# A change to a kernel

A Trainium2 kernel in raw Bass for eight cores. Each change is traced through the code before it is run; then its result is given, and at the end why.

## The inputs

From the reference program:

~~~python
D_MODEL = 1024
BATCH = 1
SEQ = 512
DEPTH = 1
MEM_LEN = 256
MLA_HEADS = 8
MLA_Q_RANK = 256
MLA_KV_RANK = 128
MLA_NOPE = 64
MLA_ROPE = 32
MLA_V = 64
ROPE_THETA = 10000.0
SB_HEADS = 8
SB_HEAD_DIM = 64
X_HEADS = 4
X_HEAD_DIM = 128
D_FF = -(-8 * D_MODEL // (3 * 256)) * 256
Q_BLOCK = 128
EPS = 1e-6
SB_WIDTH = SB_HEADS * SB_HEAD_DIM
IN_SPLITS = (MLA_Q_RANK, MLA_KV_RANK, MLA_ROPE, SB_WIDTH, SB_WIDTH, SB_WIDTH, D_MODEL, D_MODEL)
D_IN = MLA_Q_RANK + MLA_KV_RANK + MLA_ROPE + 3 * SB_WIDTH + 2 * D_MODEL
kernel_name = "hybrid_mla_stickbreaking_gated_block"
_drawn_inputs = setup_inputs
def setup_inputs(seed: int = 0) -> dict:
    key = jax.random.key(seed)
    ks = jax.random.split(key, 24)
    def w(k, shape, fan_in):
        return jax.random.normal(k, shape, jnp.float32) * (fan_in ** -0.5)
    def gain(k, shape):
        return 1.0 + 0.01 * jax.random.normal(k, shape, jnp.float32)
    L = DEPTH
    return {
        "x": jax.random.normal(ks[0], (BATCH, SEQ, D_MODEL), jnp.float32),
        "mem": jax.random.normal(ks[1], (BATCH, MEM_LEN, D_MODEL), jnp.float32),
        "positions": jnp.broadcast_to(jnp.arange(SEQ, dtype=jnp.int32)[None, :], (BATCH, SEQ)),
        "g_mix": gain(ks[2], (L, D_MODEL)),
        "w_in": w(ks[3], (L, D_MODEL, D_IN), D_MODEL),
        "b_gate": 0.01 * jax.random.normal(ks[4], (L, 2, D_MODEL), jnp.float32),
        "g_q_lat": gain(ks[5], (L, MLA_Q_RANK)),
        "w_uq": w(ks[6], (L, MLA_Q_RANK, MLA_HEADS * (MLA_NOPE + MLA_ROPE)), MLA_Q_RANK),
        "g_kv_lat": gain(ks[7], (L, MLA_KV_RANK)),
        "w_ukv": w(ks[8], (L, MLA_KV_RANK, MLA_HEADS * (MLA_NOPE + MLA_V)), MLA_KV_RANK),
        "w_a_proj": w(ks[9], (L, MLA_HEADS * MLA_V, D_MODEL), MLA_HEADS * MLA_V),
        "w_b_proj": w(ks[10], (L, SB_WIDTH, D_MODEL), SB_WIDTH),
        "w_o": w(ks[11], (L, D_MODEL, D_MODEL), D_MODEL),
        "g_x": gain(ks[12], (L, D_MODEL)),
        "g_mem": gain(ks[13], (L, D_MODEL)),
        "w_xq": w(ks[14], (L, D_MODEL, X_HEADS * X_HEAD_DIM), D_MODEL),
        "w_xkv": w(ks[15], (L, D_MODEL, 2 * X_HEADS * X_HEAD_DIM), D_MODEL),
        "w_xo": w(ks[16], (L, X_HEADS * X_HEAD_DIM, D_MODEL), X_HEADS * X_HEAD_DIM),
        "g_ffn": gain(ks[17], (L, D_MODEL)),
        "w_gate": w(ks[18], (L, D_MODEL, D_FF), D_MODEL),
        "w_up": w(ks[19], (L, D_MODEL, D_FF), D_MODEL),
        "w_down": w(ks[20], (L, D_FF, D_MODEL), D_FF),
        "g_final": gain(ks[21], (D_MODEL,)),
    }
def setup_inputs(seed=0):
    import zlib
    import numpy as np
    out = dict(_drawn_inputs(seed))
    spreads = {}
    factors = {'g_mix': 8.0,
     'b_gate': 8.0,
     'g_q_lat': 8.0,
     'g_kv_lat': 8.0,
     'g_x': 8.0,
     'g_mem': 8.0,
     'g_ffn': 8.0,
     'g_final': 5.482}
    for name, (base, spread) in spreads.items():
        noise = np.random.default_rng([zlib.crc32(name.encode()), seed]).standard_normal(out[name].shape)
        drawn = base * np.exp(spread * noise) if base else spread * noise
        out[name] = __import__('jax').numpy.asarray(drawn.astype(out[name].dtype))
    for name, factor in factors.items():
        out[name] = (out[name] * factor).astype(out[name].dtype)
    return out
~~~

## The kernel

This version passes the check below. Parts that the changes do not touch are left out, as marked.

~~~python
from contextlib import ExitStack
import concourse.bass as bass
import numpy as np
from concourse import mybir
from concourse.alu_op_type import AluOpType as ALU
F32 = mybir.dt.float32
F32R = mybir.dt.float32r
I32 = mybir.dt.int32
ACT = mybir.ActivationFunctionType
AX_X = mybir.AxisListType.X
CORES = 8
P = 128
S = 512
OWN = S // CORES
D = 1024
KD = D // P
NT = S // P
MEM = 256
NH, NOPE, ROPE, DV = 8, 64, 32, 64
QK = NOPE + ROPE
QR, KVR = 256, 128
SBD = 64
PAIRS = NH // 2
XH, XD = 4, 128
FF = 2816
FB = 512
NFB = -(-FF // FB)
FN = [min(FB, FF - b * FB) for b in range(NFB)]
EPS = 1e-6
MLA_SCALE = QK ** -0.5
SB_SCALE = SBD ** -0.5
X_SCALE = XD ** -0.5
NEG = -1.0e30
HALF_PI = float(np.pi / 2)
KB = 1024
C_CQ, C_CKV, C_SBQ = 0, QR, QR + KVR + ROPE
C_SBK, C_SBV = C_SBQ + 512, C_SBQ + 1024
C_G = C_SBV + 512
VC = (KVR + ROPE + 512) // 2
VREST = VC - KVR - ROPE
R_MIX, R_X, R_MEM, R_FFN, R_FINAL, R_BIAS, R_Q = 0, 8, 16, 24, 32, 40, 56
R_FREQ, R_QI, R_KI, R_POS, R_QROW, R_KROW, R_KV, R_END = 58, 90, 91, 95, 100, 164, 676, 804
UNITS = ([("va", 4 * VC)] * 2 + [("cq", KD * QR)] + [("gate", 2048)] * 2 + [("vb", 4 * VC)] + [("gate", 2048)] * 2 + [("vb", 4 * VC)]
# ... lines 44 to 46 left out
(U_CQ, U_SBQ, U_UQ, U_SBK, U_XK, U_XV, U_A, U_B, U_WO, U_XK2, U_XQ, U_XV2, U_XO, U_F, U_DN, U_END) = (
    2, 9, 11, 12, 18, 19, 20, 22, 24, 28, 29, 31, 32, 34, 56, 67)
U_G = (3, 4, 6, 7, 14, 15, 16, 17)
OFFS = [0]
for _name, _cols in UNITS:
    OFFS.append(OFFS[-1] + P * _cols)
SPLIT = (0, 1, 5, 8, 12, 13, U_XK, U_XV, U_XK2, U_XV2)
PIECES = 4
WARM = 18
X_CHUNKS = ((0, 1), (1, 2), (2, 4), (4, 6), (6, 8))
X_CHUNK = [c for c, (k0, k1) in enumerate(X_CHUNKS) for _ in range(k0, k1)]
V_PIECES = (((0, 1), (1, 2), (2, 4)), ((0, 2), (2, 4)))
HI_SLOT = [n % 2 if SPLIT[n] < U_XK else 0 for n in range(len(SPLIT))]
RING, S_X, S_M, S_H, S_SCORES, S_EARLY, S_MORE, SLOTS = 7, 7, 8, 9, 10, 12, 14, 18
CYCLE = [4, 5, 6, 10, 11, 0, 12, 13, 1, 2, 3, 14, 15, 16, 17]
SLOT = [u % S_H for u in range(U_XK)] + list(range(S_M)) + [S_H, 10, 11, 0, 12, 13, 1, 2, 3, 14, 15, 16, 17]
SLOT += [CYCLE[n % len(CYCLE)] for n in range(U_END - len(SLOT))]
TURN = [SLOT[:u + 1].count(SLOT[u]) for u in range(U_END)]
def build(nc, x, xo, mem, small, ukv, stream, out):
    with ExitStack() as ctx:
        arena0 = 16512
        at = [arena0]
        def sb_at(name, shape, dt, off):
            size = int(np.prod(shape[1:])) * 4
            assert off + size <= 229344, (name, off, size)
            return nc.alloc_sbuf_tensor_at(name, shape, dt, offset=off)
        def sb(name, shape, dt=F32):
            off = at[0]
            at[0] += (int(np.prod(shape[1:])) * 4 + 31) // 32 * 32
            return sb_at(name, shape, dt, off)
        def region(size):
            off = at[0]
            at[0] += size
            return off
        def sem(name):
            return ctx.enter_context(nc.semaphore(name))
        par = sb("par", [P, R_END])
        pos_f = sb("pos_f", [P, NT + 1])
        ang, turns, sin_t, cos_t = (sb(n, [P, NT + 1, ROPE]) for n in ("ang", "turns", "sin_t", "cos_t"))
        ident, ones, neg_tri, neg_ones = (sb(n, [P, P]) for n in ("ident", "ones", "neg_tri", "neg_ones"))
        consts = sb("consts", [P, 4])
        eps_c, half_pi_c, one_c = consts[:, 0:1], consts[:, 1:2], consts[:, 2:3]
        rs_own, rs_q, rs_x, rs_xs, rs_f = (sb(n, [P, 1]) for n in ("rs_own", "rs_q", "rs_x", "rs_xs", "rs_f"))
        rs_tok, rs_z, ss_c, rs_c = (sb(n, [P, NT]) for n in ("rs_tok", "rs_z", "ss_c", "rs_c"))
        stat = sb("stat", [P, 16])
        stat_x = sb("stat_x", [P, 16])
        xo_t = sb("xo_t", [P, KD, OWN])
        slot_x = at[0]
        x2_t, x3_t, x4_t, h_x = (sb(n, [P, KD, OWN]) for n in ("x2_t", "x3_t", "x4_t", "h_x"))
        slot_m = at[0]
# ... lines 97 to 101 left out
        y_t = sb_at("y_t", [P, KD, OWN], F32, at[0])
        h_own = sb("h_own", [P, KD, OWN])
        cq_sum, cq_t, sq_q = (sb(n, [P, 2, OWN]) for n in ("cq_sum", "cq_t", "sq_q"))
        oa_t, ob_t = sb("oa_t", [P, PAIRS, OWN]), sb("ob_t", [P, PAIRS, OWN])
        xp = sb_at("xp", [P, 2, MEM], F32, at[0])
        sig = sb("sig", [P, 16, OWN])
        xp_t = sb("xp_t", [P, 4, P])
        sq_sum = sb("sq_sum", [P, OWN])
        rs_end = sb("rs_end", [P, OWN])
        act_row = [sb(f"act_row{n}", [P, S]) for n in range(2)]
        dve_row = [sb(f"dve_row{n}", [P, S]) for n in range(3)]
        rope_tmp = sb("rope_tmp", [P, 256])
        c0 = at[0]
        mask_mla = sb("mask_mla", [P, S])
        c_raw = sb("c_raw", [P, NT, KVR + ROPE])
        kr_tmp, kr_one, kr = sb("kr_tmp", [P, NT, ROPE]), sb("kr_one", [P, NT, ROPE]), sb("kr", [P, NT, PAIRS, ROPE])
        cn_t, kr_t, q_abs = (sb(n, [P, S]) for n in ("cn_t", "kr_t", "q_abs"))
        q_rope = sb("q_rope", [P, 2, OWN])
        q_diag = sb("q_diag", [P, PAIRS, P])
        at[0] = max(at[0], c0 + 16 * KB)
        mask_sb = sb("mask_sb", [P, NT, OWN])
        cn = sb("cn", [P, NT, KVR])
        sbq_diag = sb("sbq_diag", [P, PAIRS, P])
        w_kv = sb("w_kv", [P, 1024])
        c1 = at[0]
        a0 = region(32 * KB)
        x_t, h_lo = sb_at("x_t", [P, KD, S], F32, a0), sb_at("h_lo", [P, KD, S], F32R, a0)
        h_hi = sb_at("h_hi", [P, KD, S], F32R, a0 + 16 * KB)
        probs, p_t, stick, sp = (sb_at(n, [P, NT, S], F32, a0 + 8 * KB * i) for i, n in enumerate(("probs", "p_t", "stick", "sp")))
        sp_after = [sb_at(f"sp_after{n}", [P, S], F32, a0 + 8 * KB + 2 * KB * n) for n in range(2)]
        o_lat = sb_at("o_lat", [P, S], F32, a0 + 12 * KB)
        xk, xv = sb_at("xk", [P, XH, MEM], F32, a0), sb_at("xv", [P, 2, S], F32, a0 + 4 * KB)
        b0 = region(16 * KB)
        x_sq = sb_at("x_sq", [P, KD, S], F32, b0)
        sbk, sbv = sb_at("sbk", [P, PAIRS, S], F32, b0), sb_at("sbv", [P, NT, S], F32, b0 + 8 * KB)
        h0 = region(16 * KB)
        w_hi = [sb_at(f"w_hi{s}", [P, 2048], F32R, h0 + 8 * KB * s) for s in range(2)]
        mem_hi = sb_at("mem_hi", [P, KD, MEM], F32R, h0 + 8 * KB)
        f_t = sb_at("f_t", [P, FF // P, OWN], F32, h0 + 8 * KB)
        f_s = [sb_at(f"f_s{n}", [P, 4, OWN], F32, h0 + 14 * KB + KB * n) for n in range(2)]
# ... lines 142 to 157 left out
        ps = [ctx.enter_context(nc.psum_tensor(f"ps{b}", [P, S], F32)) for b in range(8)]
# ... lines 159 to 163 left out
        pool_const, masks_ok, zero_ok, memsq_ok, pool_step = map(sem, ("pool_const", "masks_ok", "zero_ok", "memsq_ok", "pool_step"))
        dve_step, act_step = sem("dve_step"), sem("act_step")
        unit_done, stat_mm, rs_ok = sem("unit_done"), sem("stat_mm"), sem("rs_ok")
# ... lines 167 to 169 left out
        c_raw_ok, sbv_a_ok, sbv_b_ok, cn_ok, kr_ok, rs_z_ok = map(sem, ("c_raw_ok", "sbv_a_ok", "sbv_b_ok", "cn_ok", "kr_ok", "rs_z_ok"))
# ... lines 171 to 174 left out
            sem, ("kt_mm", "cn_t_ok", "kr_t_ok", "sbk_mm", "sbk_ok", "q_abs_mm", "q_abs_ok"))
        sbq_row_ok, sbq_mm, sbq_ok = map(sem, ("sbq_row_ok", "sbq_mm", "sbq_ok"))
        s_mm, s_min_ok, e_ok, p_ok, p_t_mm, pt_act_ok, pt_dve_ok = map(
            sem, ("s_mm", "s_min_ok", "e_ok", "p_ok", "p_t_mm", "pt_act_ok", "pt_dve_ok"))
        o_lat_mm, o_lat_ok, uv_mm, oa_ok = map(sem, ("o_lat_mm", "o_lat_ok", "uv_mm", "oa_ok"))
        g_row_ok, g_mm, g_bias_ok, g_exp_ok, sig_ok = map(sem, ("g_row_ok", "g_mm", "g_bias_ok", "g_exp_ok", "sig_ok"))
        z_mm, z_ok, l_ok, sp_ok, sums_ok, w_mm, a_ok, pvb_mm, ob_ok = map(
            sem, ("z_mm", "z_ok", "l_ok", "sp_ok", "sums_ok", "w_mm", "a_ok", "pvb_mm", "ob_ok"))
        mem_stat, mn_ok, mem_hi_ok, mem_lo_ok, xv_ok, xk_ok = map(sem, ("mem_stat", "mn_ok", "mem_hi_ok", "mem_lo_ok", "xv_ok", "xk_ok"))
        row_ok, comb_mm = sem("row_ok"), sem("comb_mm")
        m_a_ok, m_ok, x2_ok, h_x_ok, sq2_ok = map(sem, ("m_a_ok", "m_ok", "x2_ok", "h_x_ok", "sq2_ok"))
        xq_row_ok, xq_mm, xq_ok, xs_mm, xmax_ok, xe_ok, xp_ok, xt_mm, xp_t_ok, xpv_mm, xout_ok = map(
            sem, ("xq_row_ok", "xq_mm", "xq_ok", "xs_mm", "xmax_ok", "xe_ok", "xp_ok", "xt_mm", "xp_t_ok", "xpv_mm", "xout_ok"))
        x3_ok, h_f_ok, sq3_ok = map(sem, ("x3_ok", "h_f_ok", "sq3_ok"))
        f_row_ok, f_mm, f_exp_ok, f_ok = map(sem, ("f_row_ok", "f_mm", "f_exp_ok", "f_ok"))
        x4_ok, sq4_ok, end_mm, y_ok = map(sem, ("x4_ok", "sq4_ok", "end_mm", "y_ok"))
        def fl(ap):
            return ap.bitcast(F32)
        def cut(b, n, a=0):
            return ps[b][:, a:a + n * OWN].rearrange("p (k n) -> p k n", k=n)
        def halves_of(b, n, r=slice(0, P)):
            return ps[b][r, 0:n * P].rearrange("p (k i n) -> p k n i", k=n, i=2)
        def gate_up(b):
            return ps[3 + b % 2][:, 0:2 * FN[b] * OWN // P].rearrange("p (k i n) -> p k i n", i=2, n=OWN)
        def half_of(h):
            return slice(h // 2 * OWN, (h // 2 + 1) * OWN)
        def gain(row, n):
            return par[:, row:row + n].unsqueeze(2).to_broadcast([P, n, OWN])
        def tok(t):
            return slice(t * P, (t + 1) * P)
        class Steps:
            def __init__(self, eng, s):
                self.eng, self.sem, self.n = eng, s, 0
            def link(self, ins):
                ins.then_inc(self.sem, 1)
                self.n += 1
                self.eng.wait_ge(self.sem, self.n)
        def arrived(eng, u):
            eng.wait_ge(raw_in[SLOT[u]], 16 * TURN[u])
        def split_count(s, piece=0):
            return s * PIECES + piece + 1 if s < 2 else 2 * PIECES + s - 1
        block = ctx.enter_context(nc.Block())
        @block.sync
        def _(sp_q):
            def unit(u):
                if SLOT[u] in SLOT[:u]:
                    sp_q.wait_ge(unit_done, max(v for v in range(u) if SLOT[v] == SLOT[u]) + 1)
                elif SLOT[u] >= S_MORE:
                    sp_q.wait_ge(pvb_mm, 1)
# ... lines 224 to 232 left out
            def x_chunk(c):
                k0, k1 = X_CHUNKS[c]
                sp_q.dma_start(x_t[:, k0:k1, :], x[P * k0 * S:P * k1 * S].rearrange("(p k n) -> p k n", p=P, n=S)).then_inc(x_in[c], 16)
            def va_piece(s, p):
                k0, k1 = V_PIECES[s][p]
                done = va_in[s][p] if p < len(va_in[s]) else raw_in[s]
                sp_q.dma_start(w_raw[s][:, k0 * VC:k1 * VC],
                               stream[OFFS[s] + P * k0 * VC:OFFS[s] + P * k1 * VC].rearrange("(p c) -> p c", p=P)).then_inc(done, 16)
# ... lines 241 to 262 left out
        def _(pe):
            def three(acc, l_hi, l_lo, r_hi, r_lo, start, stop):
                pe.matmul(acc, l_hi, r_hi, start=start, stop=False)
                pe.matmul(acc, l_hi, r_lo, start=False, stop=False)
                return pe.matmul(acc, l_lo, r_hi, start=False, stop=stop)
            def by_depth(u, acts, bank, n, k_first=0, kts=4, start=True, stop=True):
                arrived(pe, u)
                w = w_raw[SLOT[u]]
                for kk in range(kts):
                    half = slice(kk % 2 * OWN, (kk % 2 + 1) * OWN)
                    last = pe.matmul(ps[bank][half, 0:n], acts[:, k_first + kk, :], w[:, kk * n:(kk + 1) * n],
                                     start=start and kk < 2, stop=stop and kk >= kts - 2)
                last.then_inc(unit_done, 1)
            def pair(u, acts, bank):
                by_depth(u, acts, bank, S, 0, 4, True, False)
                by_depth(u + 1, acts, bank, S, 4, 4, False, True)
            def by_columns(u, acts, bank, k_first, start, stop, n=S):
                arrived(pe, u)
                w = w_raw[SLOT[u]]
                kts = 2048 // (2 * n)
                for kk in range(kts):
                    for i in range(2):
                        c = (2 * kk + i) * n
                        last = pe.matmul(ps[bank][i * OWN:(i + 1) * OWN, 0:n], acts[:, k_first + kk, :], w[:, c:c + n],
                                         start=start and kk == 0, stop=stop and kk == kts - 1)
                last.then_inc(unit_done, 1)
            def row_sums(bank, n):
                pe.wait_ge(sq_sum_ok, n)
                for half in range(2):
                    last = pe.matmul(ps[bank][half * OWN:(half + 1) * OWN, 0:1], sq_sum[:, :], ones[:, 0:1], start=True, stop=True)
                last.then_inc(stat_mm, 1)
            def statistic(bank, c, squares, n):
                for half in range(2):
                    for k in range(n):
                        last = pe.matmul(ps[bank][half * OWN:(half + 1) * OWN, c:c + 1], squares[:, k, :], ones[:, 0:1],
                                         start=k == 0, stop=k == n - 1)
                last.then_inc(stat_mm, 1)
            def flip(bank, row, n):
                for k in range(n):
                    last = pe.transpose(ps[bank][:, tok(k)], row[:, tok(k)], ident[:, :])
                return last
# ... lines 304 to 345 left out
            def mem_keys(s, bank):
                u = SPLIT[s]
                pe.wait_ge(lo_ok, split_count(s))
                for h in range(2):
                    for k in range(KD):
                        c = slice((h * KD + k) * P, (h * KD + k + 1) * P)
                        last = three(ps[bank][:, h * MEM:(h + 1) * MEM], w_hi[HI_SLOT[s]][:, c], w_lo[SLOT[u]][:, c],
                                     mem_hi[:, k, :], mem_lo[:, k, :], k == 0, k == KD - 1)
                last.then_inc(unit_done, 1)
            def mem_values(s, bank):
                u = SPLIT[s]
                pe.wait_ge(lo_ok, split_count(s))
                for t in range(2):
                    for k in range(KD):
                        c = slice(k * 256, (k + 1) * 256)
                        last = three(ps[bank][:, t * 256:(t + 1) * 256], mem_hi[:, k, tok(t)], mem_lo[:, k, tok(t)],
                                     w_hi[HI_SLOT[s]][:, c], w_lo[SLOT[u]][:, c], k == 0, k == KD - 1)
                last.then_inc(unit_done, 1)
# ... lines 364 to 383 left out
            def sb_keys(u, s, m, bank):
                pe.wait_ge(lo_ok, split_count(s))
                for k in range(KD):
                    c = slice((m * KD + k) * P, (m * KD + k + 1) * P)
                    last = three(ps[bank][:, :], w_hi[HI_SLOT[s]][:, c], w_lo[SLOT[u]][:, c], h_hi[:, k, :], h_lo[:, k, :],
                                 k == 0, k == KD - 1)
                last.then_inc(unit_done if m else sbk_mm, 1)
# ... lines 391 to 413 left out
            pe.wait_ge(cn_t_ok, 1)
            pe.wait_ge(rs_ok, 5)
            for i in range(PAIRS):
                if i >= 2:
                    pe.wait_ge(sbk_ok, i - 1)
                pe.matmul(ps[i][:, :], q_abs[:, tok(i)], cn_t[:, :], start=True, stop=False)
            for i in range(PAIRS):
                r = slice(i * ROPE, (i + 1) * ROPE)
                pe.matmul(ps[i][:, :], q_rope[r, :, :], kr_t[r, :], start=False, stop=True).then_inc(s_mm, 1)
            for j in range(4):
                by_columns(U_G[4 + j], h_own, 5, 2 * j, j == 0, j == 3)
            pe.wait_ge(p_ok, PAIRS)
            for t in range(NT):
                for i in range(PAIRS):
# ... lines 428 to 444 left out
            pe.wait_ge(o_lat_ok, 1)
            for i in range(PAIRS):
                last = pe.matmul(ps[6][:, tok(i)], w_kv[:, S + i * P:S + (i + 1) * P], o_lat[:, tok(i)], start=True, stop=True)
            last.then_inc(uv_mm, 1)
            pe.wait_ge(g_bias_ok, 2)
            mem_values(7, 7)
            pe.wait_ge(oa_ok, 2)
            by_columns(U_A, oa_t, 4, 0, True, False)
            by_columns(U_A + 1, oa_t, 4, 2, False, True)
            for n, t in enumerate((3, 2, 1, 0)):
                pe.wait_ge(sp_ok, n + 1)
                last = pe.matmul(ps[t][:, :], neg_tri[:, :], sp[:, t, :], start=False, stop=True, skip_group_check=True)
                if n >= 2:
                    pe.wait_ge(sums_ok, n - 1)
                if n >= 1:
                    after = sp[:, 3, :] if n == 1 else sp_after[n - 2][:, :]
                    last = pe.matmul(ps[t][:, :], neg_ones[:, :], after, start=False, stop=True, skip_group_check=True)
                last.then_inc(w_mm, 1)
            def flip_rows(n, banks):
                for i in range(2):
                    pe.wait_ge(row_ok, 2 * n + i - 1)
                    for k in range(2):
                        last = pe.transpose(ps[banks[i]][:, tok(k)], act_row[0][:, tok(2 * i + k)], ident[:, :])
                    last.then_inc(comb_mm, 1)
            pe.wait_ge(xv_ok, 1)
            pe.wait_ge(xk_ok, 1)
            flip_rows(1, (7, 5))
            pe.wait_ge(a_ok, NT)
            for i in range(PAIRS):
                for t in range(NT):
                    last = pe.matmul(ps[6][:, tok(i)], sbv[:, t, tok(i)], stick[:, t, tok(i)], start=t == 0, stop=t == NT - 1)
            last.then_inc(pvb_mm, 1)
            pe.wait_ge(ob_ok, 2)
            by_columns(U_B, ob_t, 0, 0, True, False)
            by_columns(U_B + 1, ob_t, 0, 2, False, True)
            pe.wait_ge(m_a_ok, 2)
            flip_rows(2, (7, 6))
            for j in range(4):
                pe.wait_ge(m_ok, j // 2 + 1)
                by_columns(U_WO + j, m_t, 1, 2 * j, j == 0, j == 3)
# ... lines 485 to 491 left out
            pe.wait_ge(xq_row_ok, 1)
            flip(7, act_row[1], 4).then_inc(xq_mm, 1)
            pe.wait_ge(xq_ok, 1)
            pe.wait_ge(xk_ok, 2)
            for h in (0, 2, 1, 3):
                last = pe.matmul(ps[0][half_of(h), h % 2 * MEM:(h % 2 + 1) * MEM], xq_t[:, h, :], xk[:, h, :], start=True, stop=True)
            last.then_inc(xs_mm, 1)
            pe.wait_ge(xv_ok, 1)
            mem_values(9, 2)
            pe.wait_ge(xp_ok, 2)
# ... lines 502 to 505 left out
            pe.wait_ge(xp_t_ok, 1)
            pe.wait_ge(xv_ok, 2)
            for h in range(XH):
                for j in range(2):
# ... lines 510 to 515 left out
            def turn(b):
                pe.wait_ge(f_row_ok, b + 1)
                if b >= 2:
                    pe.wait_ge(f_ok, b - 1)
                flip(3 + b % 2, act_row[b % 2], FN[b] // P).then_inc(f_mm, 1)
            for b in range(NFB):
                kts = 1024 // FN[b]
# ... lines 523 to 540 left out
        def _(act):
            steps = Steps(act, act_step)
            def inv_rms(dst, src, size):
                steps.link(act.activation(dst, src, ACT.Ln, scale=1.0 / size, bias=eps_c[0:dst.shape[0], :]))
                act.activation(dst, dst, ACT.Exp, scale=-0.5).then_inc(rs_ok, 1)
                steps.rs += 1
                act.wait_ge(rs_ok, steps.rs)
            steps.rs = 0
            def split_hi(s, pieces=1, piece=0):
                u = SPLIT[s]
                if s < 2 and piece < V_PIECES[s][-1][0]:
                    act.wait_ge(va_in[s][[k0 <= piece < k1 for k0, k1 in V_PIECES[s]].index(True)], 16)
                else:
                    arrived(act, u)
                if HI_SLOT[s] in HI_SLOT[:s]:
                    act.wait_ge(unit_done, max(SPLIT[n] for n in range(s) if HI_SLOT[n] == HI_SLOT[s]) + 1)
                c = UNITS[u][1] // pieces
                part = slice(piece * c, (piece + 1) * c)
                act.activation(w_hi[HI_SLOT[s]][:, part], w_raw[SLOT[u]][:, part], ACT.Copy).then_inc(hi_ok, 1)
            act.dma_start(par[:, 0:R_QROW], small[:, 0:R_QROW]).then_inc(small_in, 16)
            act.preload_act_table_set("natural_log_exp_and_others")
            for k in range(KD):
                split_hi(k // PIECES, PIECES, k % PIECES)
                if k == 0:
                    act.wait_ge(small_in, 16)
                act.wait_ge(x_in[X_CHUNK[k]], 16)
                act.activation(h_hi[:, k, :], x_t[:, k, :], ACT.Copy, scale=par[:, R_MIX + k:R_MIX + k + 1]).then_inc(h_hi_ok, 1)
                act.activation(x_sq[:, k, :], x_t[:, k, :], ACT.Square).then_inc(x_sq_ok, 1)
            act.wait_ge(xo_in, 16)
            act.activation(sq[:, :, :], xo_t[:, :, :], ACT.Square).then_inc(sq_own_ok, 1)
            act.wait_ge(pool_const, 1)
            split_hi(2)
            act.wait_ge(stat_mm, 1)
            inv_rms(rs_tok[:, :], ps[7][:, 0:NT], D)
            act.wait_ge(unit_done, 2)
            for t in range(NT):
                act.wait_ge(c_raw_ok, t + 1)
                act.activation(sbv[:, t, 0:VREST], ps[t][:, KVR + ROPE:VC], ACT.Copy, scale=rs_tok[:, t:t + 1]).then_inc(sbv_a_ok, 1)
            act.wait_ge(stat_mm, 2)
            inv_rms(rs_own[:, :], ps[6][:, 0:1], D)
            act.wait_ge(unit_done, U_CQ + 1)
            act.activation(act_row[0][:, 0:QR], ps[5][:, 0:QR], ACT.Copy, scale=rs_own[:, :]).then_inc(cq_row_ok, 1)
            for t in range(NT):
                steps.link(act.activation(act_row[1][:, 0:KVR], c_raw[:, t, 0:KVR], ACT.Square, accum_out=ss_c[:, t:t + 1]))
# ... lines 585 to 594 left out
            def rest_out(t):
                act.activation(sbv[:, t, VREST:S], ps[t][:, 0:VC], ACT.Copy, scale=rs_tok[:, t:t + 1]).then_inc(sbv_b_ok, 1)
            act.wait_ge(unit_done, SPLIT[3] + 1)
            rest_out(0)
            rest_out(1)
            split_hi(4)
            act.wait_ge(unit_done, U_UQ + 1)
            act.activation(act_row[1][:, :], ps[5][:, :], ACT.Copy, scale=rs_q[:, :]).then_inc(qn_row_ok, 1)
            rest_out(2)
            rest_out(3)
            split_hi(5)
            act.wait_ge(kt_mm, 1)
            act.activation(cn_t[:, :], ps[0][:, :], ACT.Copy).then_inc(cn_t_ok, 1)
            act.wait_ge(sbk_mm, 1)
            act.activation(sbk[:, 0, :], ps[2][:, :], ACT.Copy).then_inc(sbk_ok, 1)
            act.wait_ge(unit_done, U_SBK + 1)
            act.activation(sbk[:, 1, :], ps[3][:, :], ACT.Copy).then_inc(sbk_ok, 1)
            act.wait_ge(q_abs_mm, 1)
            act.wait_ge(mem_stat, 1)
            act.activation(q_abs[:, :], ps[5][:, :], ACT.Copy).then_inc(q_abs_ok, 1)
            inv_rms(rs_mem[:, :], ps[1][:, 0:MEM], D)
            split_hi(6)
            act.wait_ge(sbk_mm, 2)
            act.activation(sbk[:, 2, :], ps[4][:, :], ACT.Copy).then_inc(sbk_ok, 1)
            act.wait_ge(unit_done, U_SBK + 2)
            act.activation(sbk[:, 3, :], ps[6][:, :], ACT.Copy).then_inc(sbk_ok, 1)
            def keys_out(u, n, bank):
                act.wait_ge(unit_done, u + 1)
                act.activation(xk[:, 2 * n:2 * n + 2, :], ps[bank][:, :].rearrange("p (h n) -> p h n", h=2), ACT.Copy).then_inc(xk_ok, 1)
            def values_out(u, n, bank):
                act.wait_ge(unit_done, u + 1)
                act.activation(xv[:, :, 256 * n:256 * (n + 1)], ps[bank][:, :].rearrange("p (t n) -> p t n", t=2), ACT.Copy).then_inc(xv_ok, 1)
            act.wait_ge(mn_ok, 1)
            act.activation(mem_hi[:, :, :], mem_t[:, :, :], ACT.Copy).then_inc(mem_hi_ok, 1)
            for i in range(PAIRS):
                act.wait_ge(s_min_ok, i + 1)
                act.activation(probs[:, i, :], probs[:, i, :], ACT.Exp, bias=stat[:, i:i + 1], scale=-1.0,
                               accum_out=stat[:, 4 + i:5 + i]).then_inc(e_ok, 1)
            for t in range(2):
                act.wait_ge(p_t_mm, t + 1)
                act.activation(p_t[:, t, :], ps[t][:, :], ACT.Copy).then_inc(pt_act_ok, 1)
            act.wait_ge(g_bias_ok, 2)
            act.activation(sig[:, :, :], sig[:, :, :], ACT.Exp, scale=-1.0).then_inc(g_exp_ok, 1)
            keys_out(U_XK, 0, 5)
            split_hi(7)
            act.wait_ge(o_lat_mm, 1)
            act.activation(o_lat[:, :], ps[6][:, :], ACT.Copy).then_inc(o_lat_ok, 1)
            for n, t in enumerate((3, 2, 1, 0)):
                act.wait_ge(z_ok, n + 1)
                steps.link(act.activation(stick[:, t, :], ps[t][:, :], ACT.Abs))
                steps.link(act.activation(stick[:, t, :], stick[:, t, :], ACT.Exp, scale=-1.0))
                act.activation(stick[:, t, :], stick[:, t, :], ACT.Ln, bias=one_c).then_inc(l_ok, 1)
            values_out(U_XV, 0, 7)
            def rows_out(u, bank):
                act.wait_ge(unit_done, u + 1)
                for i in range(2):
                    c = slice(i * 256, (i + 1) * 256)
                    act.activation(act_row[0][:, c], ps[bank][:, c], ACT.Copy).then_inc(row_ok, 1)
            rows_out(U_A + 1, 4)
            for n, t in enumerate((3, 2, 1, 0)):
                act.wait_ge(w_mm, n + 1)
                act.activation(stick[:, t, :], ps[t][:, :], ACT.Exp).then_inc(a_ok, 1)
            def squares(src, ready, done):
                for i in range(2):
                    act.wait_ge(ready, i + 1)
                    act.activation(sq[:, 4 * i:4 * i + 4, :], src[:, 4 * i:4 * i + 4, :], ACT.Square).then_inc(done, 1)
            split_hi(8)
            rows_out(U_B + 1, 0)
            rows_out(U_WO + 3, 1)
            keys_out(U_XK2, 1, 4)
            squares(x2_t, x2_ok, sq2_ok)
            split_hi(9)
            act.wait_ge(unit_done, U_XQ + 2)
            act.activation(act_row[1][:, :], ps[3][:, :], ACT.Copy).then_inc(xq_row_ok, 1)
            act.wait_ge(stat_mm, 4)
            inv_rms(rs_x[:, :], ps[5][:, 0:1], D)
# ... lines 671 to 675 left out
            act.wait_ge(xt_mm, 1)
            act.activation(xp_t[:, :, :], ps[6][:, :].rearrange("p (k n) -> p k n", k=4), ACT.Copy).then_inc(xp_t_ok, 1)
            rows_out(U_XO + 1, 3)
            squares(x3_t, x3_ok, sq3_ok)
            act.wait_ge(stat_mm, 5)
            inv_rms(rs_f[:, :], ps[5][:, 0:1], D)
            def hidden_exp(b):
                n = FN[b] // P
                act.wait_ge(f_mm, b + 1)
                if b >= 2:
                    act.wait_ge(f_ok, b - 1)
                act.activation(f_e[b % 2][:, 0:n, :], gate_up(b)[:, :, 0, :], ACT.Exp, scale=-1.0).then_inc(f_exp_ok, 1)
            for b in range(NFB):
                if b:
                    hidden_exp(b - 1)
                act.wait_ge(unit_done, min(U_F + 4 * b + 4, U_DN))
                act.activation(act_row[b % 2][:, 0:FN[b]], ps[b % 2][:, 0:FN[b]], ACT.Copy, scale=rs_f[:, :]).then_inc(f_row_ok, 1)
            hidden_exp(NFB - 1)
            rows_out(U_END - 1, 5)
# ... lines 695 to 727 left out
        def _(dve):
            steps = Steps(dve, dve_step)
            def split_lo(s, pieces=1, piece=0):
                u = SPLIT[s]
                c = UNITS[u][1] // pieces
                part = slice(piece * c, (piece + 1) * c)
                dve.wait_ge(hi_ok, split_count(s, piece))
                dve.tensor_tensor(w_lo[SLOT[u]][:, part], w_raw[SLOT[u]][:, part], fl(w_hi[HI_SLOT[s]][:, part]), ALU.subtract).then_inc(lo_ok, 1)
            dve.memset(ones[:, :], 1.0).then_inc(warm_ok, 1)
            dve.wait_ge(small_in, 16)
            def square_sum(k):
                return dve.tensor_tensor(x_sq[:, 0, :], x_sq[:, 0, :], x_sq[:, k, :], ALU.add)
            for k in range(KD):
# ... lines 741 to 743 left out
                dve.scalar_tensor_tensor(out=h_lo[:, k, :], in0=x_t[:, k, :], scalar=par[:, R_MIX + k:R_MIX + k + 1],
                                         in1=fl(h_hi[:, k, :]), op0=ALU.mult, op1=ALU.subtract).then_inc(h_ok, 1)
                if k >= 2:
                    steps.link(square_sum(k - 1))
            square_sum(KD - 1).then_inc(x_sum_ok, 1)
            dve.wait_ge(xo_in, 16)
            dve.tensor_tensor(h_own[:, :, :], xo_t[:, :, :], gain(R_MIX, KD), ALU.mult).then_inc(h_own_ok, 1)
            def add_squares(ready, n):
                dve.wait_ge(ready, n)
                dve.reduce_sum(sq_sum[:, :], sq[:, :, :].rearrange("p k n -> p n k"), AX_X).then_inc(sq_sum_ok, 1)
            add_squares(sq_own_ok, 1)
            c1, c2 = 6.28125, 0.0019350051879882812
            c3 = float(2 * np.pi - c1 - c2)
            magic = 1.5 * 2.0 ** 23
            a, tn = ang[:, :, :], turns[:, :, :]
            steps.link(dve.tensor_copy(pos_f[:, :], par[:, R_POS:R_POS + NT + 1].bitcast(I32)))
            steps.link(dve.tensor_tensor(a, par[:, R_FREQ:R_FREQ + ROPE].unsqueeze(1).to_broadcast([P, NT + 1, ROPE]),
                                         pos_f[:, :].unsqueeze(2).to_broadcast([P, NT + 1, ROPE]), ALU.mult))
            for unit in (4096.0, 1.0):
                steps.link(dve.tensor_scalar(tn, a, 1.0 / (2 * np.pi * unit), magic, ALU.mult, ALU.add))
                steps.link(dve.tensor_scalar(tn, tn, magic, unit, ALU.subtract, ALU.mult))
                for c in (c1, c2, c3):
                    steps.link(dve.scalar_tensor_tensor(out=a, in0=tn, scalar=-c, in1=a, op0=ALU.mult, op1=ALU.add))
            pi32 = 3.1415925
            steps.link(dve.tensor_scalar(a, a, pi32, -pi32, ALU.min, ALU.max))
            dve.scalar_tensor_tensor(out=tn, in0=a, scalar=-1.0, in1=a, op0=ALU.mult, op1=ALU.min).then_inc(trig_arg, 1)
            split_lo(2)
            dve.wait_ge(rs_ok, 1)
            dve.wait_ge(unit_done, 2)
            for t in range(NT):
                dve.tensor_scalar(c_raw[:, t, :], ps[t][:, 0:KVR + ROPE], rs_tok[:, t:t + 1], None, ALU.mult).then_inc(c_raw_ok, 1)
            def gate_row(g):
                dve.wait_ge(unit_done, U_G[4 * g + 3] + 1)
                dve.tensor_scalar(dve_row[2][:, :], ps[4 + g][:, :], rs_own[:, :], None, ALU.mult).then_inc(g_row_ok, 1)
            def gate_bias(g):
                dve.wait_ge(g_mm, g + 1)
                dve.tensor_tensor(sig[:, KD * g:KD * (g + 1), :], cut(7, KD), gain(R_BIAS + KD * g, KD), ALU.add).then_inc(g_bias_ok, 1)
            dve.wait_ge(rs_ok, 2)
            split_lo(3)
            dve.wait_ge(cq_mm, 1)
# ... lines 784 to 786 left out
            def rope(out, tmp, src, trig):
                h = ROPE // 2
                dve.tensor_tensor(tmp(0, h), src(h, ROPE), trig(sin_t, 0, h), ALU.mult)
                dve.tensor_tensor(tmp(h, ROPE), src(0, h), trig(sin_t, h, ROPE), ALU.mult)
                steps.link(dve.tensor_tensor(out, src(0, ROPE), trig(cos_t, 0, ROPE), ALU.mult))
                return dve.tensor_tensor(out, out, tmp(0, ROPE), ALU.add)
            dve.wait_ge(trig_ok, 2)
            dve.wait_ge(c_raw_ok, NT)
            rope(kr_one[:, :, :], lambda i, j: kr_tmp[:, :, i:j], lambda i, j: c_raw[:, :, KVR + i:KVR + j],
                 lambda tr, i, j: tr[:, 0:NT, i:j]).then_inc(kr_ok, 1)
            dve.wait_ge(kr_ok, 1)
            dve.tensor_copy(kr[:, :, :, :], kr_one[:, :, :].unsqueeze(2).to_broadcast([P, NT, PAIRS, ROPE])).then_inc(kr_ok, 1)
            dve.wait_ge(rs_ok, 3)
            for t in range(NT):
                dve.scalar_tensor_tensor(out=cn[:, t, :], in0=c_raw[:, t, 0:KVR], scalar=rs_c[:, t:t + 1],
                                         in1=par[:, R_KV:R_KV + KVR], op0=ALU.mult, op1=ALU.mult).then_inc(cn_ok, 1)
            gate_row(0)
            gate_bias(0)
            split_lo(4)
            dve.wait_ge(rs_ok, 4)
            dve.wait_ge(unit_done, U_UQ + 1)
            steps.link(dve.tensor_scalar(dve_row[2][:, 0:NH * ROPE], ps[6][:, 0:NH * ROPE], rs_q[:, :], None, ALU.mult))
            heads = [t[:, 0:NH * ROPE].rearrange("p (h d) -> p h d", h=NH) for t in (dve_row[0], rope_tmp, dve_row[2])]
            rope(heads[0], lambda i, j: heads[1][:, :, i:j], lambda i, j: heads[2][:, :, i:j],
                 lambda tr, i, j: tr[:, NT:NT + 1, i:j].to_broadcast([P, NH, j - i])).then_inc(rope_row_ok, 1)
            dve.tensor_scalar(dve_row[1][:, :], ps[4][:, :], rs_own[:, :], None, ALU.mult).then_inc(sbq_row_ok, 1)
            def diagonal(dst, bank, done):
                for half in range(2):
                    r = slice(half * OWN, (half + 1) * OWN)
                    dve.reduce_sum(dst[r, :, r], halves_of(bank, PAIRS, r), AX_X).then_inc(done, 1)
# ... lines 817 to 826 left out
            diagonal(sbq_diag, 7, sbq_ok)
            dve.wait_ge(rs_ok, 5)
            for k in range(KD):
                last = dve.scalar_tensor_tensor(out=mem_t[:, k, :], in0=mem_t[:, k, :], scalar=par[:, R_MEM + k:R_MEM + k + 1],
# ... lines 831 to 833 left out
            dve.wait_ge(mem_hi_ok, 1)
            dve.tensor_tensor(mem_lo[:, :, :], mem_t[:, :, :], fl(mem_hi[:, :, :]), ALU.subtract).then_inc(mem_lo_ok, 1)
            dve.wait_ge(masks_ok, NT + 1)
            for i in range(PAIRS):
                dve.wait_ge(s_mm, i + 1)
                dve.tensor_tensor_reduce(out=probs[:, i, :], in0=ps[i][:, :], in1=mask_mla[:, :], scale=-MLA_SCALE, scalar=3.0e38,
                                         op0=ALU.add, op1=ALU.min, accum_out=stat[:, i:i + 1]).then_inc(s_min_ok, 1)
            dve.wait_ge(e_ok, PAIRS)
            steps.link(dve.reciprocal(stat[:, 8:12], stat[:, 4:8]))
            for i in range(PAIRS):
                dve.tensor_scalar(probs[:, i, :], probs[:, i, :], stat[:, 8 + i:9 + i], None, ALU.mult).then_inc(p_ok, 1)
            gate_row(1)
            for t in range(2, NT):
# ... lines 847 to 854 left out
            for n, t in enumerate((3, 2, 1, 0)):
                dve.wait_ge(z_mm, n + 1)
                z = ps[t][:, :].rearrange("p (h n) -> p h n", h=NH)
                dve.scalar_tensor_tensor(out=z, in0=z, scalar=rs_z[:, t:t + 1],
                                         in1=mask_sb[:, t:t + 1, :].to_broadcast([P, NH, OWN]), op0=ALU.mult, op1=ALU.add).then_inc(z_ok, 1)
            def softplus(n):
                t = 3 - n
                dve.wait_ge(l_ok, n + 1)
                dve.scalar_tensor_tensor(out=sp[:, t, :], in0=ps[t][:, :], scalar=0.0, in1=stick[:, t, :],
                                         op0=ALU.max, op1=ALU.add).then_inc(sp_ok, 1)
                if n in (1, 2):
                    dve.wait_ge(sp_ok, n + 1)
                    if n == 2:
                        dve.wait_ge(sums_ok, 1)
                    before = sp[:, 3, :] if n == 1 else sp_after[0][:, :]
                    dve.tensor_tensor(sp_after[n - 1][:, :], sp[:, t, :], before, ALU.add).then_inc(sums_ok, 1)
            softplus(0)
            dve.wait_ge(uv_mm, 1)
            for half in range(2):
                r = slice(half * OWN, (half + 1) * OWN)
                dve.tensor_copy(oa_t[r, :, :], ps[6][r, :].rearrange("p (i n) -> p i n", i=PAIRS)[:, :, r]).then_inc(oa_ok, 1)
            softplus(1)
            softplus(2)
            softplus(3)
            def halves(n):
                for i in range(2):
                    dve.wait_ge(comb_mm, 2 * n + i - 1)
                    yield i, slice(4 * i, 4 * i + 4)
            for i, f in halves(1):
                dve.tensor_tensor(m_a[:, f, :], cut((7, 5)[i], 4), sig[:, f, :], ALU.mult).then_inc(m_a_ok, 1)
            dve.wait_ge(pvb_mm, 1)
            for half in range(2):
                r = slice(half * OWN, (half + 1) * OWN)
                dve.tensor_copy(ob_t[r, :, :], ps[6][r, :].rearrange("p (i n) -> p i n", i=PAIRS)[:, :, r]).then_inc(ob_ok, 1)
            split_lo(8)
            dve.wait_ge(m_a_ok, 2)
            for i, f in halves(2):
                steps.link(dve.tensor_tensor(m_t[:, f, :], cut((7, 6)[i], 4), sig[:, KD + 4 * i:KD + 4 * i + 4, :], ALU.mult))
                dve.tensor_tensor(m_t[:, f, :], m_t[:, f, :], m_a[:, f, :], ALU.add).then_inc(m_ok, 1)
            def residual(n, new, old, banks, added, h, row, done=None):
                for i, f in halves(n):
                    dve.tensor_tensor(new[:, f, :], cut(banks[i], 4), old[:, f, :], ALU.add).then_inc(added, 1)
                    dve.wait_ge(added, i + 1)
                    ins = dve.tensor_tensor(h[:, f, :], new[:, f, :], gain(row + 4 * i, 4), ALU.mult)
                    if done:
                        ins.then_inc(done, 1)
                return ins
# ... lines 902 to 906 left out
            dve.reduce_sum(xq_t[:, :, :], halves_of(7, XH), AX_X).then_inc(xq_ok, 1)
            dve.wait_ge(rs_ok, 6)
            steps.link(dve.tensor_scalar(rs_xs[:, :], rs_x[:, :], X_SCALE, None, ALU.mult))
            dve.wait_ge(xs_mm, 1)
# ... lines 911 to 914 left out
            for h in range(2):
                dve.tensor_scalar(xp[:, h, :], xp[:, h, :], stat_x[:, 12 + h:13 + h], None, ALU.mult).then_inc(xp_ok, 1)
            dve.wait_ge(xpv_mm, 1)
            dve.tensor_copy(xout_t[:, :, :], cut(5, XH)).then_inc(xout_ok, 1)
# ... lines 919 to 932 left out
def kernel(x, mem, positions, g_mix, w_in, b_gate, g_q_lat, w_uq, g_kv_lat, w_ukv, w_a_proj, w_b_proj, w_o, g_x, g_mem,
# ... lines 934 to 942 left out
    def rows(w):
        return w.reshape(-1, P, w.shape[1]).transpose(1, 0, 2)
    def by_k(w, per):
        r = rows(w)
        return [r[:, k:k + per, :].reshape(P, -1) for k in range(0, r.shape[1], per)]
    def by_tile(w):
        r = rows(w).reshape(P, KD, -1, P).transpose(0, 2, 1, 3)
        return [r[:, m:m + 2].reshape(P, -1) for m in range(0, r.shape[1], 2)]
    def blocks(w, n=S):
        return [w[:, c:c + n] for c in range(0, w.shape[1], n)]
    def by_sides(w):
        tiles = blocks(w, P)
        return by_k(cat(tiles[0::2] + tiles[1::2], 1), 2)
# ... lines 956 to 972 left out
    def feature_rows(a):
        return _np.ascontiguousarray(a.T.reshape(-1, P, a.shape[0]).transpose(1, 0, 2))
# ... lines 975 to 992 left out
    args = [nc.dram_tensor(n, a.shape, _mybir.dt.from_np(a.dtype), kind="ExternalInput").ap() for n, a in in_maps[0].items()]
    args.append(nc.dram_tensor("y", (P, KD, OWN), _mybir.dt.float32, kind="ExternalOutput").ap())
# ... lines 995 to 998 left out
~~~

## The check

Each version is built for the chip and then run in the instruction-level simulator with its race detector on. The run must end, and the outputs must be finite and agree with the reference within bounds. A version can fail by a data race, a semaphore race, a deadlock, NaN or inf, wrong values, a read of memory that it has not written, or a refusal by the build. The simulator fills memory that was never written with NaN and refuses most reads of bytes that still belong to an earlier tile.

## Change 1, to the kernel above

~~~diff
--- before.py
+++ after.py
@@ -83,7 +83,9 @@
         par = sb("par", [P, R_END])
         pos_f = sb("pos_f", [P, NT + 1])
         ang, turns, sin_t, cos_t = (sb(n, [P, NT + 1, ROPE]) for n in ("ang", "turns", "sin_t", "cos_t"))
-        ident, ones, neg_tri, neg_ones = (sb(n, [P, P]) for n in ("ident", "ones", "neg_tri", "neg_ones"))
+        ident, ones = sb("ident", [P, P]), sb("ones", [P, P])
+        tri_r, ones_r = (sb_at(n, [P, P], F32R, at[0] + P * 4 * i) for i, n in enumerate(("tri_r", "ones_r")))
+        neg_tri, neg_ones = sb("neg_tri", [P, P]), sb("neg_ones", [P, P])
         consts = sb("consts", [P, 4])
         eps_c, half_pi_c, one_c = consts[:, 0:1], consts[:, 1:2], consts[:, 2:3]
         rs_own, rs_q, rs_x, rs_xs, rs_f = (sb(n, [P, 1]) for n in ("rs_own", "rs_q", "rs_x", "rs_xs", "rs_f"))
@@ -108,8 +110,12 @@
         xp_t = sb("xp_t", [P, 4, P])
         sq_sum = sb("sq_sum", [P, OWN])
         rs_end = sb("rs_end", [P, OWN])
-        act_row = [sb(f"act_row{n}", [P, S]) for n in range(2)]
+        act_row = [sb("act_row0", [P, S])]
+        spare_rows = [slot_m, slot_m + 2 * KB] + [at[0] + 2 * KB * n for n in range(4)]
+        act_row.append(sb("act_row1", [P, S]))
         dve_row = [sb(f"dve_row{n}", [P, S]) for n in range(3)]
+        sp_hi = [sb_at(f"sp_hi{n}", [P, S], F32R, off) for n, off in enumerate(spare_rows[:4])]
+        after_hi = [sb_at(f"after_hi{n}", [P, S], F32R, off) for n, off in enumerate(spare_rows[4:])]
         rope_tmp = sb("rope_tmp", [P, 256])
         c0 = at[0]
         mask_mla = sb("mask_mla", [P, S])
@@ -129,6 +135,8 @@
         h_hi = sb_at("h_hi", [P, KD, S], F32R, a0 + 16 * KB)
         probs, p_t, stick, sp = (sb_at(n, [P, NT, S], F32, a0 + 8 * KB * i) for i, n in enumerate(("probs", "p_t", "stick", "sp")))
         sp_after = [sb_at(f"sp_after{n}", [P, S], F32, a0 + 8 * KB + 2 * KB * n) for n in range(2)]
+        sp_lo = sb_at("sp_lo", [P, NT, S], F32R, a0 + 24 * KB)
+        after_lo = [sb_at(f"after_lo{n}", [P, S], F32R, a0 + 8 * KB + 2 * KB * n) for n in range(2)]
         o_lat = sb_at("o_lat", [P, S], F32, a0 + 12 * KB)
         xk, xv = sb_at("xk", [P, XH, MEM], F32, a0), sb_at("xv", [P, 2, S], F32, a0 + 4 * KB)
         b0 = region(16 * KB)
@@ -181,6 +189,7 @@
         z_mm, z_ok, l_ok, sp_ok, sums_ok, w_mm, a_ok, pvb_mm, ob_ok = map(
             sem, ("z_mm", "z_ok", "l_ok", "sp_ok", "sums_ok", "w_mm", "a_ok", "pvb_mm", "ob_ok"))
         mem_stat, mn_ok, mem_hi_ok, mem_lo_ok, xv_ok, xk_ok = map(sem, ("mem_stat", "mn_ok", "mem_hi_ok", "mem_lo_ok", "xv_ok", "xk_ok"))
+        tri_ok, sp_hi_ok, sp_lo_ok, after_hi_ok, after_lo_ok = map(sem, ("tri_ok", "sp_hi_ok", "sp_lo_ok", "after_hi_ok", "after_lo_ok"))
         row_ok, comb_mm = sem("row_ok"), sem("comb_mm")
         m_a_ok, m_ok, x2_ok, h_x_ok, sq2_ok = map(sem, ("m_a_ok", "m_ok", "x2_ok", "h_x_ok", "sq2_ok"))
         xq_row_ok, xq_mm, xq_ok, xs_mm, xmax_ok, xe_ok, xp_ok, xt_mm, xp_t_ok, xpv_mm, xout_ok = map(
@@ -451,14 +460,18 @@
             pe.wait_ge(oa_ok, 2)
             by_columns(U_A, oa_t, 4, 0, True, False)
             by_columns(U_A + 1, oa_t, 4, 2, False, True)
+            def add_product(t, w, hi, lo):
+                pe.matmul(ps[t][:, :], w[:, :], hi, start=False, stop=True, skip_group_check=True)
+                return pe.matmul(ps[t][:, :], w[:, :], lo, start=False, stop=True, skip_group_check=True)
+            pe.wait_ge(tri_ok, 2)
             for n, t in enumerate((3, 2, 1, 0)):
-                pe.wait_ge(sp_ok, n + 1)
-                last = pe.matmul(ps[t][:, :], neg_tri[:, :], sp[:, t, :], start=False, stop=True, skip_group_check=True)
+                pe.wait_ge(sp_lo_ok, n + 1)
+                last = add_product(t, tri_r, sp_hi[t][:, :], sp_lo[:, t, :])
+                if n == 1:
+                    last = add_product(t, ones_r, sp_hi[3][:, :], sp_lo[:, 3, :])
                 if n >= 2:
-                    pe.wait_ge(sums_ok, n - 1)
-                if n >= 1:
-                    after = sp[:, 3, :] if n == 1 else sp_after[n - 2][:, :]
-                    last = pe.matmul(ps[t][:, :], neg_ones[:, :], after, start=False, stop=True, skip_group_check=True)
+                    pe.wait_ge(after_lo_ok, n - 1)
+                    last = add_product(t, ones_r, after_hi[n - 2][:, :], after_lo[n - 2][:, :])
                 last.then_inc(w_mm, 1)
             def flip_rows(n, banks):
                 for i in range(2):
@@ -468,11 +481,12 @@
                     last.then_inc(comb_mm, 1)
             pe.wait_ge(xv_ok, 1)
             pe.wait_ge(xk_ok, 1)
-            flip_rows(1, (7, 5))
-            pe.wait_ge(a_ok, NT)
-            for i in range(PAIRS):
-                for t in range(NT):
-                    last = pe.matmul(ps[6][:, tok(i)], sbv[:, t, tok(i)], stick[:, t, tok(i)], start=t == 0, stop=t == NT - 1)
+            for n, t in enumerate((3, 2, 1, 0)):
+                if n == 2:
+                    flip_rows(1, (7, 5))
+                pe.wait_ge(a_ok, n + 1)
+                for i in range(PAIRS):
+                    last = pe.matmul(ps[6][:, tok(i)], sbv[:, t, tok(i)], stick[:, t, tok(i)], start=n + i == 0, stop=True, skip_group_check=True)
             last.then_inc(pvb_mm, 1)
             pe.wait_ge(ob_ok, 2)
             by_columns(U_B, ob_t, 0, 0, True, False)
@@ -559,6 +573,9 @@
                 act.activation(w_hi[HI_SLOT[s]][:, part], w_raw[SLOT[u]][:, part], ACT.Copy).then_inc(hi_ok, 1)
             act.dma_start(par[:, 0:R_QROW], small[:, 0:R_QROW]).then_inc(small_in, 16)
             act.preload_act_table_set("natural_log_exp_and_others")
+            act.wait_ge(pool_const, 1)
+            act.activation(tri_r[:, :], neg_tri[:, :], ACT.Copy).then_inc(tri_ok, 1)
+            act.activation(ones_r[:, :], neg_ones[:, :], ACT.Copy).then_inc(tri_ok, 1)
             for k in range(KD):
                 split_hi(k // PIECES, PIECES, k % PIECES)
                 if k == 0:
@@ -639,21 +656,32 @@
             split_hi(7)
             act.wait_ge(o_lat_mm, 1)
             act.activation(o_lat[:, :], ps[6][:, :], ACT.Copy).then_inc(o_lat_ok, 1)
+            def soft_hi(n):
+                act.wait_ge(sp_ok, n + 1)
+                act.activation(sp_hi[3 - n][:, :], sp[:, 3 - n, :], ACT.Copy).then_inc(sp_hi_ok, 1)
+            def sums_hi(n):
+                act.wait_ge(sums_ok, n + 1)
+                act.activation(after_hi[n][:, :], sp_after[n][:, :], ACT.Copy).then_inc(after_hi_ok, 1)
             for n, t in enumerate((3, 2, 1, 0)):
                 act.wait_ge(z_ok, n + 1)
                 steps.link(act.activation(stick[:, t, :], ps[t][:, :], ACT.Abs))
                 steps.link(act.activation(stick[:, t, :], stick[:, t, :], ACT.Exp, scale=-1.0))
                 act.activation(stick[:, t, :], stick[:, t, :], ACT.Ln, bias=one_c).then_inc(l_ok, 1)
-            values_out(U_XV, 0, 7)
+                if n >= 1:
+                    soft_hi(n - 1)
+            sums_hi(0)
+            sums_hi(1)
+            soft_hi(3)
             def rows_out(u, bank):
                 act.wait_ge(unit_done, u + 1)
                 for i in range(2):
                     c = slice(i * 256, (i + 1) * 256)
                     act.activation(act_row[0][:, c], ps[bank][:, c], ACT.Copy).then_inc(row_ok, 1)
-            rows_out(U_A + 1, 4)
             for n, t in enumerate((3, 2, 1, 0)):
                 act.wait_ge(w_mm, n + 1)
                 act.activation(stick[:, t, :], ps[t][:, :], ACT.Exp).then_inc(a_ok, 1)
+                if n == 1:
+                    rows_out(U_A + 1, 4)
             def squares(src, ready, done):
                 for i in range(2):
                     act.wait_ge(ready, i + 1)
@@ -752,6 +780,11 @@
                 dve.wait_ge(ready, n)
                 dve.reduce_sum(sq_sum[:, :], sq[:, :, :].rearrange("p k n -> p n k"), AX_X).then_inc(sq_sum_ok, 1)
             add_squares(sq_own_ok, 1)
+            split_lo(2)
+            dve.wait_ge(rs_ok, 1)
+            dve.wait_ge(unit_done, 2)
+            for t in range(NT):
+                dve.tensor_scalar(c_raw[:, t, :], ps[t][:, 0:KVR + ROPE], rs_tok[:, t:t + 1], None, ALU.mult).then_inc(c_raw_ok, 1)
             c1, c2 = 6.28125, 0.0019350051879882812
             c3 = float(2 * np.pi - c1 - c2)
             magic = 1.5 * 2.0 ** 23
@@ -767,11 +800,6 @@
             pi32 = 3.1415925
             steps.link(dve.tensor_scalar(a, a, pi32, -pi32, ALU.min, ALU.max))
             dve.scalar_tensor_tensor(out=tn, in0=a, scalar=-1.0, in1=a, op0=ALU.mult, op1=ALU.min).then_inc(trig_arg, 1)
-            split_lo(2)
-            dve.wait_ge(rs_ok, 1)
-            dve.wait_ge(unit_done, 2)
-            for t in range(NT):
-                dve.tensor_scalar(c_raw[:, t, :], ps[t][:, 0:KVR + ROPE], rs_tok[:, t:t + 1], None, ALU.mult).then_inc(c_raw_ok, 1)
             def gate_row(g):
                 dve.wait_ge(unit_done, U_G[4 * g + 3] + 1)
                 dve.tensor_scalar(dve_row[2][:, :], ps[4 + g][:, :], rs_own[:, :], None, ALU.mult).then_inc(g_row_ok, 1)
@@ -866,16 +894,34 @@
                     dve.wait_ge(sp_ok, n + 1)
                     if n == 2:
                         dve.wait_ge(sums_ok, 1)
-                    before = sp[:, 3, :] if n == 1 else sp_after[0][:, :]
-                    dve.tensor_tensor(sp_after[n - 1][:, :], sp[:, t, :], before, ALU.add).then_inc(sums_ok, 1)
+                    earlier = sp[:, 3, :] if n == 1 else sp_after[0][:, :]
+                    dve.tensor_tensor(sp_after[n - 1][:, :], sp[:, t, :], earlier, ALU.add).then_inc(sums_ok, 1)
+            def soft_lo(n):
+                t = 3 - n
+                dve.wait_ge(sp_hi_ok, n + 1)
+                if n < 3:
+                    dve.wait_ge(sums_ok, max(n, 1))
+                dve.tensor_tensor(sp_lo[:, t, :], sp[:, t, :], fl(sp_hi[t][:, :]), ALU.subtract).then_inc(sp_lo_ok, 1)
+            def sums_lo(n):
+                dve.wait_ge(after_hi_ok, n + 1)
+                dve.wait_ge(sums_ok, 2)
+                dve.tensor_tensor(after_lo[n][:, :], sp_after[n][:, :], fl(after_hi[n][:, :]), ALU.subtract).then_inc(after_lo_ok, 1)
             softplus(0)
             dve.wait_ge(uv_mm, 1)
             for half in range(2):
                 r = slice(half * OWN, (half + 1) * OWN)
                 dve.tensor_copy(oa_t[r, :, :], ps[6][r, :].rearrange("p (i n) -> p i n", i=PAIRS)[:, :, r]).then_inc(oa_ok, 1)
             softplus(1)
+            soft_lo(0)
             softplus(2)
+            soft_lo(1)
             softplus(3)
+            soft_lo(2)
+            sums_lo(0)
+            sums_lo(1)
+            soft_lo(3)
+            dve.wait_ge(unit_done, U_XV + 1)
+            dve.tensor_copy(xv[:, :, 0:256], ps[7][:, :].rearrange("p (t n) -> p t n", t=2)).then_inc(xv_ok, 1)
             def halves(n):
                 for i in range(2):
                     dve.wait_ge(comb_mm, 2 * n + i - 1)
~~~

### Trace

1. The diff, in order.
 - Constants: `tri_r`, `ones_r` (F32R, 512 B per partition each) are placed at `at[0]` and `at[0]+512` without advancing `at[0]`; `neg_tri`, `neg_ones` are allocated after them.
 - Rows: `sp_hi[0..3]` at `slot_m`, `slot_m+2K` and the first two of four 2 KiB rows after `act_row0`; `after_hi[0..1]` at the last two.
 - `sp_lo` on `sp`, `after_lo` on `sp_after`; five semaphores.
 - PE: stick-breaking sums as F32R hi/lo products; the PV product loops over t outside, with one start, and `flip_rows(1)` inside it.
 - ACT: early casts of the constants, `soft_hi`, `sums_hi`; `values_out(U_XV,0,7)` removed; `rows_out(U_A+1,4)` moved.
 - DVE: the `c_raw` block moved ahead of the angles; `soft_lo`, `sums_lo`; the `xv` copy from ps7.

2. Do the constants overlap something live? With base B, `tri_r` is at B and `ones_r` at B+512; the `sb` calls then give `neg_tri` B and `neg_ones` B+512. Each F32R name is its own F32 source. ACT writes them in place with `ACT.Copy`, and the values suggested by the names (0 and -1) survive rounding. PE waits `tri_ok` 2 before its first read.

3. Are the sources written before the cast? `act.wait_ge(pool_const, 1)` precedes both casts. The lines where Pool builds `neg_tri` are left out, so whether `pool_const` follows them cannot be read here. The printed lines show only that `pool_const` guards Pool's constants, among them what ACT needs for `eps_c`. The early wait comes after the `small` DMA is issued, and no printed ACT increment is shown feeding Pool's constants.

4. Row addresses. After `act_row0`, offset R holds `act_row1`, R+2K `dve_row0`, R+4K `dve_row1`, R+6K `dve_row2`. So `sp_hi[2]`=act_row1, `sp_hi[3]`=dve_row0, `after_hi[0]`=dve_row1, `after_hi[1]`=dve_row2.
 Could an earlier reader still be there? Every new write waits on `sp_ok` or `sums_ok`. ACT has already passed `o_lat_mm` 1 and `g_bias_ok` 2. The latter follows `g_mm` 2, the flip of `dve_row[2]`. The query, rope and sbq row flips precede `o_lat_mm` on PE. `act_row[1]` is next written after `unit_done` reaches `U_XQ+2`, later on PE than the products.

5. `slot_m` is raw slot 8. `SLOT` gives units 8 and 17 slot 8; the lists for 18 onward hold 0..7, 9..17 and no 8, so no later unit takes slot 8. Unit 17 is read by `by_columns(U_G[7],...)`, before the p transposes, hence before `uv_mm` and `sp_ok` 3. The overlays (lines 97 to 101) are left out. If `m_a` is one, its first write waits `comb_mm` 1, which PE increments after all w products; the Trainium skill's TensorE page states matmuls complete in program order. `m_t` is written later still.

6. In-place subtraction: can `sp_lo` destroy `sp` before a reader? `sp[3]` is read by ACT (`sp_hi_ok` 1) and by the first sum (`sums_ok` 1); `soft_lo(0)` waits both. `sp[2]`: `sp_hi_ok` 2 and `sums_ok` 1. `sp[1]`: `sp_hi_ok` 3 and `sums_ok` 2. `sp[0]` enters no sum; `sp_hi_ok` 4 suffices. `sp_after[0]` is read by ACT and by sum 2: `sums_lo(0)` waits `after_hi_ok` 1 and `sums_ok` 2. `sums_lo(1)` waits 2 and 2. All hold.

7. Deadlock, run by hand.
 - ACT: l_ok 1; l_ok 2, soft_hi(0); l_ok 3, soft_hi(1); l_ok 4, soft_hi(2); sums_hi(0), sums_hi(1), soft_hi(3).
 - DVE: softplus(0) after l_ok 1; uv_mm; softplus(1) after l_ok 2; soft_lo(0) needs hi 1; softplus(2) needs l_ok 3; soft_lo(1) needs hi 2; softplus(3) needs l_ok 4, raised before ACT waits `sp_ok` 3 in soft_hi(2); then soft_lo(2), sums_lo(0), sums_lo(1), soft_lo(3).
 Each wait is fed by an earlier item on the other list. `uv_mm` needs only `o_lat_ok`, issued by ACT before its loop. PE trips take `sp_lo_ok` 1, 2, 3, 4 and `after_lo_ok` 1, 2, all supplied.

8. PE products: t=3 gets tri·sp3; t=2 adds ones·sp3; t=1 adds ones·(sp3+sp2); t=0 adds ones·(sp3+sp2+sp1). This matches the old sums, each as hi plus lo with an exactly representable weight. Operands are both F32R and written as F32R by ACT and DVE, the form `three` already uses. ps[t] is written only after `sp_lo_ok`, hence after ACT's Abs and DVE's max read the bank. `sp_hi` reaches PE through DVE's wait on `sp_hi_ok`.

9. PV in ps6: does one start serve four column groups? Only n=0, i=0 starts. The Trainium skill's PSUM page says `first_mm` clears the bits of the whole bank over the written quadrants, and a matmul without it overwrites where the bit is clear. Output covers 128 partitions, so i=1..3 at n=0 overwrite and n=1..3 add, over disjoint columns. The intervening flips go to banks 7 and 5. The old ps6 content was copied out before `oa_ok` 2, which PE has waited.

10. The moved row exit: ACT, after `a_ok` 2, runs `rows_out`, raising `row_ok` 1 and 2; PE flips at n=2. PE has finished every `w_mm` increment before this loop, so ACT proceeds to `a_ok` 3 and 4 without needing the flips. ps0 is reused by `U_B` after PE waited `a_ok` 4.

11. `xv`: DVE waits `unit_done` U_XV+1=20, copies ps7 to columns 0:256, raises `xv_ok`. Could ACT's later increment meet PE's wait for 1? `values_out` for U_XV2 depends on `mem_values(9,2)`, issued after PE's wait on `xv_ok` 1, so no. PE overwrites ps7 in the flip after that wait. The old `probs` bytes under `xv` were consumed before unit 19 ran.

12. `c_raw` move: DVE needs `split_hi(2)`, `rs_ok` 1 and `unit_done` 2. ACT provides the first two before any printed wait on `trig_arg`; lines 585 to 594 are left out. ACT's `c_raw_ok` waits are met sooner. ACT reads each ps[t] after `c_raw_ok` t+1, so the bank is not shared.

13. Slots 14 to 17 wait `pvb_mm` 1, now raised by the final n=3, i=3 matmul, after all reads of `stick`, `sbv` and `sp_lo`.

14. No fault was found in the printed order. The riskiest accesses are the in-place `sp_lo` writes, closed by `dve.wait_ge(sums_ok, max(n, 1))` together with `sp_hi_ok`. What remains open is the unseen Pool order before `pool_const` and the `slot_m` overlays. The forecast is a pass.

Verdict before the run: it passes the check (chance of passing: 85 in 100).

### Result

The version passed the check. It also gave the right result on a Trainium2 chip.

## Why change 1 passed

A near version deadlocked:

~~~text
DeadlockException: Deadlock detected!
simulate(): machine quiescent with 17 timeline(s) still parked — deadlock:
  core 0 I-1014: parked on SemWait { wait: SyncWait { sync_type: semaphore, id: 210, ant_name: Some("xv_ok"), wait_mode: sem_ge_imm, wait_value: Some(1), wait_reg: None }, receive_overhead_ns: 12 }
  core 0 I-1716: parked on SemWait { wait: SyncWait { sync_type: semaphore, id: 140, ant_name: Some("unit_done"), wait_mode: sem_ge_imm, wait_value: Some(24), wait_reg: None }, receive_overhead_ns: 8 }
[cut]
~~~

From that version to this one:

~~~diff
--- before.py
+++ after.py
@@ -921,4 +921,6 @@
             sums_lo(1)
             soft_lo(3)
+            dve.wait_ge(unit_done, U_XV + 1)
+            dve.tensor_copy(xv[:, :, 0:256], ps[7][:, :].rearrange("p (t n) -> p t n", t=2)).then_inc(xv_ok, 1)
             def halves(n):
                 for i in range(2):
~~~

The easiest place to break was the hand-off of the first half of `xv`. The change deletes `values_out(U_XV, 0, 7)` from ACT, the only earlier source of `xv_ok` 1, while PE still runs `pe.wait_ge(xv_ok, 1)` before `flip_rows(1, (7, 5))`. The DVE copy now supplies that count. It waits on `unit_done`, `U_XV + 1` = 20, raised by `mem_values(7, 7)`, which PE issues before its wait on `xv_ok`. Nothing before the copy on DVE needs `xv_ok`, so no cycle forms. PE's wait on `xv_ok` also keeps PE from overwriting ps7 before the copy has read it.

The near version lacks exactly those two lines. Its message shows a timeline, likely PE, parked on `xv_ok` 1. No other call that raises `xv_ok` is printed; the copy of U_XV2's values, in left-out lines, would need `mem_values(9, 2)`, which PE issues behind the same wait. The timeline parked on `unit_done` 24 is likely ACT in `rows_out(U_B + 1, 0)` (23 + 1): the `U_B` products sit behind PE's stalled wait. The engine names are not in the printed message.

The deciding rule comes from the code: a semaphore wait needs an increment that can be reached without passing that wait. The chip run also gave the right result.

The trace in hindsight. The forecast was right. Step 11 decided it: DVE raises `xv_ok` after `unit_done` 20, and U_XV2's increment lies behind PE's wait. Step 7 did not put this copy in its hand run, and step 14 ranked the in-place `sp_lo` writes as riskier. 

Steps 3, 5 and 12 rested on left-out lines, as they partly say. So did step 11's `values_out` for U_XV2, whose call is not printed. Step 4's claim that the sbq flip precedes `o_lat_mm` also did: that flip is not printed. For this run, the result settles the Pool order before `pool_const` and the `slot_m` overlays.

To carry over. When a PSUM evacuation moves from one engine to another, check that the new copy raises the semaphore the consumer still waits on, and that every wait ahead of the copy can be met before that consumer's wait.
